# Gated linear attention block, squared-ReLU MLP and final RMS norm

A Trainium2 kernel in Tile, and a series of changes to it. Each change is traced through the code, then its result is given.

The kernel streams weight rows from HBM through `raw` tiles, and `parts` splits each into a rounded `hi` half on ScalarE and a residual `lo` half on VectorE, so that three TensorE products stand for one fp32 product. `natural` accumulates token-major results over 16 `kt` steps and `turned` accumulates feature-major keys, queries and MLP activations over 8 `kp` steps, both in PSUM banks of the `acc` tag. Other work, such as the decay gate, the scores, `attend` and the transposes in `turn`, waits in the queue `side`; `pump` pops one entry per call and `flush` empties the rest. The down projection combines 256-column blocks in a seven-product scheme for most steps and adds into `h`. Semaphores, slot reuse and same-bank order come from the framework's tracking of each tile's accesses; `issue_after` adds only an order within one engine.

## The inputs

The reference program's inputs, by name, type and shape:

~~~text
x: float32 [1, 256, 2048]
gla_norm: float32 [1, 2048]
gla_w_in: float32 [1, 2048, 6160]
gla_w_gate_up: float32 [1, 16, 1024]
gla_b_gate: float32 [1, 1024]
gla_o_norm: float32 [1, 512]
gla_w_out: float32 [1, 2048, 2048]
s5_norm: float32 [0, 2048]
s5_w_in: float32 [0, 2048, 1024]
s5_lam_re: float32 [0, 64, 64]
s5_lam_im: float32 [0, 64, 64]
s5_log_dt: float32 [0, 64]
s5_b_re: float32 [0, 64, 64, 16]
s5_b_im: float32 [0, 64, 64, 16]
s5_c_re: float32 [0, 64, 16, 64]
s5_c_im: float32 [0, 64, 16, 64]
s5_d: float32 [0, 1024]
s5_w_out: float32 [0, 1024, 4096]
mlp_norm: float32 [1, 2048]
mlp_w_up: float32 [1, 2048, 8192]
mlp_w_down: float32 [1, 8192, 2048]
final_norm: float32 [2048]
~~~

## The kernel

This version passes the check below.

~~~python
from collections import deque
from contextlib import ExitStack
import concourse.bass as bass
import concourse.tile as tile
from concourse import mybir
from concourse._compat import with_exitstack
from concourse.masks import make_identity
F32 = mybir.dt.float32
F32R = mybir.dt.float32r
AF = mybir.ActivationFunctionType
ALU = mybir.AluOpType
P = 128
T = 256
NT = T // P
D = 2048
KT = D // P
HEADS = 4
DK = 256
DV = 512
KEYW = HEADS * DK
RANK = 16
CHUNK = 64
GATE_TEMP = 16.0
HID = 8192
EPS = 1e-6
G = 1024
GT = 512
WMAX = G + RANK
SLOT = 1088
OFF = 48
ROUNDS = HID // D
WARM = 9
FINE = 3
@with_exitstack
def tile_gla_mlp(ctx, tc, x, xt, cols, w_vg, w_in, w_gate, w_out, w_up, w_down, final_norm, out):
    nc = tc.nc
    const = ctx.enter_context(tc.tile_pool(name="const", bufs=1))
    big = ctx.enter_context(tc.tile_pool(name="big", bufs=2))
    mid = ctx.enter_context(tc.tile_pool(name="mid", bufs=1))
    wpool = ctx.enter_context(tc.tile_pool(name="wpool", bufs=4))
    tmp = ctx.enter_context(tc.tile_pool(name="tmp", bufs=2))
    st = ctx.enter_context(tc.tile_pool(name="st", bufs=4))
    acc_p = ctx.enter_context(tc.tile_pool(name="acc_p", bufs=6, space=bass.MemoryType.PSUM))
    aux_p = ctx.enter_context(tc.tile_pool(name="aux_p", bufs=2, space=bass.MemoryType.PSUM))
    def acc_banks(n):
        return [acc_p.tile([P, 512], F32, tag="acc", name="acc") for _ in range(n)]
    def aux_bank():
        return aux_p.tile([P, 512], F32, tag="aux", name="aux")
    side = deque()
    def pump(n=1):
        with tc.issue_after(last_hi[0].ins), tc.issue_after(last_lo[0].ins):
            for _ in range(n):
                if side:
                    side.popleft()()
    def flush():
        while side:
            side.popleft()()
    last_load, last_hi, last_lo = [None], [None], [None]
    def slots(off=0):
        return [wpool.tile([P, SLOT], F32R, tag=i, name=i)[:, off:] for i in ("hi", "lo")]
    def parts(raw, n, to, pieces=None):
        hi, lo = to
        for s in (slice(*p) for p in pieces or [(0, n)]):
            last_hi[0] = nc.scalar.copy(hi[:, s], raw[:, s])
            last_lo[0] = nc.vector.tensor_tensor(lo[:, s], raw[:, s], hi[:, s].bitcast(F32), op=ALU.subtract)
        return hi, lo
    def weights(src, n, pieces=None, room=None, skip=0, keep=False, off=0):
        to = room or slots(off)
        raw = wpool.tile([P, WMAX], F32, tag="raw", name="raw", bufs=5)
        for s in (slice(*p) for p in pieces or [(0, n)]):
            dst = raw[:, s]
            if len(src.shape) == 3:
                dst = dst.rearrange("p (i c) -> p i c", i=2)
                last_load[0] = nc.sync.dma_start(out=dst, in_=src)
            else:
                last_load[0] = nc.sync.dma_start(out=dst, in_=src[:, s])
        both = parts(raw, n, to, pieces or [(skip, n)])
        return (raw, both) if keep else both
    def halves(o, x, w, first, last):
        n = w.shape[-1]
        for c in range(0, n, T) if n % T == 0 else (0,):
            m = slice(c, c + T) if n % T == 0 else slice(0, n)
            nc.tensor.matmul(o[:, m], x, w[:, m], start=first and c == 0, stop=last, skip_group_check=True)
    def natural(ah, al, source, n, cuts, pumps=1, ahead=None, even=(0, 8)):
        acc = acc_banks(NT * len(cuts))
        acc = [acc[t * len(cuts) : (t + 1) * len(cuts)] for t in range(NT)]
        for kt in range(KT):
            wh, wl = weights(source(kt), n, ahead and ahead(kt), off=0 if kt in even else 16)
            for t in range(NT):
                sh, sl = (a[:, kt, t * P : (t + 1) * P] for a in (ah, al))
                for i, (s, w) in enumerate(((sh, wh), (sh, wl), (sl, wh))):
                    for c, (lo, hi) in enumerate(cuts):
                        halves(acc[t][c], s, w[:, lo:hi], kt == 0 and i == 0, kt == KT - 1 and i == 2)
            if kt < KT - 1:
                pump(pumps)
        return acc
    def turned(ah, al, w, c0, even=(0, 4)):
        acc = acc_banks(GT // P // 2)
        for kp in range(KT // 2):
            wh, wl = weights(w[2 * kp * P : 2 * (kp + 1) * P, c0 : c0 + GT].rearrange("(i p) c -> p i c", p=P), 2 * GT, off=0 if kp in even else OFF)
            for i in range(2):
                kt = 2 * kp + i
                for j in range(GT // P):
                    s = slice(i * GT + j * P, i * GT + (j + 1) * P)
                    o = acc[j // 2][:, j % 2 * T : (j % 2 + 1) * T]
                    for n, (u, m) in enumerate(((wh, ah), (wh, al), (wl, ah))):
                        nc.tensor.matmul(
                            o, u[:, s], m[:, kt], start=kt == 0 and n == 0 and j % 2 == 0,
                            stop=kt == KT - 1 and n == 2, skip_group_check=True,
                        )
                if kt < KT - 1:
                    pump()
        return acc
    HALF = [(0, 512), (512, 1024)]
    def rows(w, c0, n=G, r0=0):
        return lambda kt: w[r0 + kt * P : r0 + (kt + 1) * P, c0 : c0 + n]
    colt = const.tile([P, 44], F32, name="colt")
    nc.scalar.dma_start(out=colt, in_=cols)
    g1 = lambda kt: colt[:, kt : kt + 1]
    g2 = lambda kt: colt[:, KT + kt : KT + kt + 1]
    go = lambda i: colt[:, 2 * KT + i : 2 * KT + i + 1]
    bg = lambda i: colt[:, 2 * KT + 4 + i : 2 * KT + 5 + i]
    ones = const.tile([P, P], F32, name="ones")
    nc.vector.memset(ones, 1.0)
    warm = aux_bank()
    for _ in range(WARM):
        nc.tensor.matmul(warm[:, :P], ones, ones, start=True, stop=True)
    one = const.tile([P, 1], F32, name="one")
    nc.scalar.copy(one, ones[:, :1])
    ident = const.tile([P, P], F32, name="ident")
    make_identity(nc, ident)
    mhalf = const.tile([P, 1], F32, name="mhalf")
    nc.gpsimd.memset(mhalf, -0.5)
    kab = big.tile([P, 2, 8, T], F32, tag="C", name="kab")
    zz = big.tile([P, 2, 8, T], F32, tag="C", name="zz")
    xth, xtl = (big.tile([P, KT, T], F32R, tag="A" + i, name="x" + i, bufs=1) for i in "hl")
    xv = xt.rearrange("(kt p) t -> p kt t", p=P)
    xr = zz.rearrange("p a b t -> p (a b) t")
    cuts = [(0, 264), (264, 528), (528, WMAX)]
    x_done = [0]
    x_loads = {0: 1, 1: 2, 2: 3, 3: 4, 4: 6, 5: 8, 6: 12, 8: KT}
    def input_tile(kt):
        if kt in x_loads:
            s = slice(0 if kt == 0 else x_done[0], x_loads[kt])
            nc.sync.dma_start(out=xr[:, s, :], in_=xv[:, s, :])
            x_done[0] = x_loads[kt]
        nc.scalar.activation(xth[:, kt, :], xr[:, kt, :], AF.Copy, scale=g1(kt))
        nc.vector.scalar_tensor_tensor(
            xtl[:, kt, :], xr[:, kt, :], g1(kt), xth[:, kt, :].bitcast(F32), op0=ALU.mult, op1=ALU.subtract
        )
        return cuts if kt == 0 else [(0, 528), (528, WMAX)] if kt < FINE else None
    h = const.tile([P, NT, D], F32, name="h")
    GR = 64 + RANK
    wgu = mid.tile([GR, KEYW], F32, tag="db", name="wgu")
    wgs = mid.tile([GR, KEYW], F32R, tag="qt", name="wgs")
    r1 = const.tile([P, NT], F32, name="r1")
    r1k = const.tile([P, NT], F32, name="r1k")
    def clear_gate():
        nc.gpsimd.memset(wgu, 0.0)
        nc.gpsimd.memset(gn, 0.0)
    def load_h(t, half):
        c = slice(half * G, (half + 1) * G)
        with tc.issue_after(last_load[0].ins):
            nc.sync.dma_start(out=h[:, t, c], in_=x[t * P : (t + 1) * P, c])
    def load_gate():
        for p in (0, 32, 64):
            nc.scalar.dma_start(out=wgu[p : p + RANK, :], in_=w_gate)
    ms1 = st.tile([P, NT], F32, name="ms1")
    def rsqrt(dst, ms):
        nc.gpsimd.tensor_tensor(dst, ms, mhalf, op=ALU.pow)
    def token_ssq(t):
        nc.scalar.activation(
            kab[:, 0].rearrange("p b c -> p (b c)"), h[:, t, :], AF.Square,
            accum_out=ms1[:, t : t + 1],
        )
    def token_rsqrt():
        nc.vector.tensor_scalar(ms1, ms1, 1.0 / D, EPS, op0=ALU.mult, op1=ALU.add)
        for t in range(NT):
            rsqrt(r1[:, t : t + 1], ms1[:, t : t + 1])
        nc.vector.tensor_scalar(r1k, r1, DK ** -0.5, None, op0=ALU.mult)
    def split_gate():
        nc.scalar.copy(wgs, wgu)
        nc.vector.tensor_tensor(wgs[64:GR, :], wgu[64:GR, :], wgs[64:GR, :].bitcast(F32), op=ALU.subtract)
    nothing = lambda: None
    side.extend([clear_gate] + [nothing] * 4 + [load_gate] + [nothing] * 2 + [split_gate])
    side.extend([lambda t=t, c=c: load_h(t, c) for t in range(NT) for c in range(2)])
    side.extend([lambda: token_ssq(0), lambda: (token_ssq(1), token_rsqrt())])
    vh = big.tile([P, NT, D], F32R, tag="B", name="vh")
    vl = big.tile([P, NT, D], F32R, tag="B", name="vl")
    gn = const.tile([P, NT, GR], F32, name="gn")
    def put_v(bank, n, t, c0):
        nc.scalar.activation(vh[:, t, c0 : c0 + n], bank[:, :n], AF.Copy, scale=r1[:, t : t + 1])
        nc.vector.scalar_tensor_tensor(
            vl[:, t, c0 : c0 + n], bank[:, :n], r1[:, t : t + 1],
            vh[:, t, c0 : c0 + n].bitcast(F32), op0=ALU.mult, op1=ALU.subtract,
        )
    acc = natural(xth, xtl, rows(w_vg, 0, WMAX), WMAX, cuts, ahead=input_tile)
    flush()
    for t in range(NT):
        put_v(acc[t][0], 264, t, 0)
        put_v(acc[t][1], 264, t, 264)
        put_v(acc[t][2], 496, t, 528)
        for p in (0, 32, 64):
            nc.scalar.activation(gn[:, t, p : p + RANK], acc[t][2][:, 496:512], AF.Copy, scale=r1[:, t : t + 1])
    gt = const.tile([GR, T], F32R, name="gt")
    db = None
    dq = const.tile([P, 8, 2], F32, name="dq")
    z0, z1 = (zz[:, i].rearrange("p a t -> p (a t)") for i in range(2))
    z1v = zz[:, 1].rearrange("p a (b s) -> p a b s", b=2)
    z0v = zz[:, 0].rearrange("p a (b s) -> p a b s", b=2)
    z0c = zz[:, 0].rearrange("p a (b s) -> p a b s", b=4)
    def turn_gate():
        b = aux_bank()
        for t in range(NT):
            nc.tensor.transpose(b[:GR, t * P : (t + 1) * P], gn[:, t, :], ident)
        nc.scalar.copy(gt, b[:GR, :T])
        m = slice(32, 32 + RANK)
        nc.vector.tensor_tensor(gt[m, :], b[m, :T], gt[m, :].bitcast(F32), op=ALU.subtract)
    def gate_logits(i):
        b = aux_bank()
        for j in range(2):
            c = 2 * i + j
            nc.tensor.matmul(b[:, j * T : (j + 1) * T], wgs[:, c * P : (c + 1) * P], gt, start=True, stop=True)
        for j in range(2):
            c = 2 * i + j
            o = slice(c * T, (c + 1) * T)
            s = b[:, j * T : (j + 1) * T]
            nc.scalar.activation(z0[:, o], s, AF.Abs, bias=bg(c))
            nc.vector.tensor_scalar(z1[:, o], s, bg(c), 0.0, op0=ALU.add, op1=ALU.min)
    def part(i):
        return slice(i * KEYW, (i + 1) * KEYW), slice(4 * i, 4 * i + 4)
    def gate_exp():
        nc.scalar.activation(z0, z0, AF.Exp, scale=-1.0)
    def gate_ln():
        nc.scalar.activation(z0, z0, AF.Ln, bias=1.0)
    def gate_log(i):
        o, _ = part(i)
        nc.vector.tensor_tensor(z1[:, o], z1[:, o], z0[:, o], op=ALU.subtract)
    def gate_scan(c):
        for lo, hi, before in ((0, P, 0.0), (T - CHUNK, T, 0.0), (P, T - CHUNK, zz[:, 0, c, T - 1 :])):
            nc.vector.tensor_tensor_scan(
                zz[:, 0, c, lo:hi], ones[:, : hi - lo], zz[:, 1, c, lo:hi], before, op0=ALU.mult, op1=ALU.add
            )
    def gate_spans(i):
        _, c = part(i)
        end = z0c[:, c, 1:3, CHUNK - 1 :].to_broadcast([P, 4, 2, P])
        nc.vector.tensor_tensor(z1v[:, c], end, z0v[:, c], op=ALU.subtract)
    def gate_spans_even():
        nonlocal db
        db = mid.tile([P, 8, 2, CHUNK], F32, tag="db", name="db")
        end = z0c[:, :, 0::3, CHUNK - 1 :].to_broadcast([P, 8, 2, CHUNK])
        nc.vector.tensor_tensor(db, end, z0c[:, :, 0::3, :], op=ALU.subtract)
    def gate_decays():
        nc.scalar.activation(z1, z1, AF.Exp, scale=1.0 / GATE_TEMP)
    def gate_decays_even():
        nc.scalar.activation(db, db, AF.Exp, scale=1.0 / GATE_TEMP)
        nc.scalar.activation(dq, z0v[:, :, 1, CHUNK - 1 :: CHUNK], AF.Exp, scale=1.0 / GATE_TEMP)
    gate = [turn_gate]
    gate += [lambda i=i: gate_logits(i) for i in range(4)]
    gate += [gate_exp, gate_ln]
    gate += [lambda i=i: gate_log(i) for i in range(2)]
    gate += [lambda c=c: gate_scan(c) for c in range(8)]
    gate += [lambda i=i: gate_spans(i) for i in range(2)]
    gate += [gate_spans_even, gate_decays, gate_decays_even]
    for g in gate:
        side.extend([g, nothing])
    def decay_k(c):
        kc = kab[:, 0, c].rearrange("p (b s) -> p b s", b=4)
        kb = kab[:, 1, c, :P].rearrange("p (b s) -> p b s", b=2)
        nc.vector.tensor_tensor(kb, kc[:, 0::3], db[:, c], op=ALU.mult)
        nc.vector.tensor_tensor(kab[:, 0, c], kab[:, 0, c], zz[:, 1, c], op=ALU.mult)
    for half in range(2):
        acc = turned(xth, xtl, w_in, KEYW + half * GT)
        for b in range(2):
            c0 = 4 * half + 2 * b
            nc.scalar.copy(kab[:, 0, c0 : c0 + 2], acc[b].rearrange("p (i t) -> p i t", i=2))
    side.extend([lambda c=c: decay_k(c) for c in range(8)])
    QW = T + 3 * CHUNK
    qt = mid.tile([P, 8, QW], F32, tag="qt", name="qt")
    def extend_q(c):
        nc.scalar.copy(qt[:, c, T : T + CHUNK], qt[:, c, CHUNK:P])
        nc.vector.tensor_tensor(
            qt[:, c, T + CHUNK :].rearrange("p (b s) -> p b s", b=2),
            qt[:, c, P:T].rearrange("p (b s) -> p b s", b=2),
            dq[:, c, :].unsqueeze(2).to_broadcast([P, 2, CHUNK]),
            op=ALU.mult,
        )
    for half in range(2):
        acc = turned(xth, xtl, w_in, half * GT)
        for b in range(2):
            c0 = 4 * half + 2 * b
            nc.scalar.copy(qt[:, c0 : c0 + 2, :T], acc[b].rearrange("p (i t) -> p i t", i=2))
        side.extend([lambda c=c: extend_q(c) for c in range(4 * half, 4 * half + 4)])
    ath = [None] * HEADS
    atl = [None] * HEADS
    def scores(hd):
        ba, bb = aux_bank(), aux_bank()
        c0 = 2 * hd
        def mm(o, k, q):
            for c in range(2):
                nc.tensor.matmul(o, kab[:, k[0], c0 + c, k[1] : k[1] + P], q(qt[:, c0 + c]), start=c == 0, stop=c == 1)
        mm(bb[:, P:T], (1, 0), lambda q: q[:, :T].rearrange("p (b s) -> p b s", b=4)[:, 0::3])
        mm(ba[:, CHUNK:T], (0, 0), lambda q: q[:, T:])
        mm(bb[:, :P], (0, P), lambda q: q[:, P:T])
        a_h = tmp.tile([P, 3 * P], F32R, tag="ath", name="ath", bufs=4)
        a_l = tmp.tile([P, 3 * P], F32R, tag="atl", name="atl", bufs=4)
        first, last = slice(0, CHUNK), slice(CHUNK, P)
        for t, parts, b, src, dst, n in (
            (0, slice(0, P), ba, CHUNK, CHUNK, 3 * CHUNK),
            (0, first, bb, P, 0, CHUNK),
            (1, slice(0, P), bb, 0, T, CHUNK),
            (1, last, bb, T - CHUNK, T + CHUNK, CHUNK),
        ):
            o = slice(dst, dst + n)
            nc.scalar.activation(a_h[parts, o], b[parts, src : src + n], AF.Copy, scale=r1[parts, t : t + 1])
            nc.vector.scalar_tensor_tensor(
                a_l[parts, o], b[parts, src : src + n], r1[parts, t : t + 1], a_h[parts, o].bitcast(F32),
                op0=ALU.mult, op1=ALU.subtract,
            )
        for a in (a_h, a_l):
            nc.gpsimd.memset(a[last, :CHUNK].bitcast(F32), 0.0)
            nc.gpsimd.memset(a[first, T + CHUNK :].bitcast(F32), 0.0)
        ath[hd], atl[hd] = a_h, a_l
    side.extend([lambda: None] + [lambda hd=hd: scores(hd) for hd in range(HEADS)])
    acc = natural(xth, xtl, rows(w_in, 3 * KEYW), G, HALF)
    flush()
    for t in range(NT):
        for c in range(2):
            put_v(acc[t][c], 512, t, G + 512 * c)
    on = big.tile([P, NT, D], F32, tag="C", name="on")
    def attend(hd, t):
        o = aux_bank()
        blocks = [(0, 0)] if t == 0 else [(0, P), (1, T)]
        vs = slice(hd * DV, (hd + 1) * DV)
        n = 0
        for src, lo in blocks:
            a_h, a_l = (a[hd][:, lo : lo + P] for a in (ath, atl))
            for s, v in ((a_h, vh), (a_h, vl), (a_l, vh)):
                nc.tensor.matmul(o, s, v[:, src, vs], start=n == 0, stop=n == 3 * len(blocks) - 1)
                n += 1
        ss = st.tile([P, 1], F32, tag="oss", name="oss")
        sq = tmp.tile([P, DV], F32, tag="t512", name="sq", bufs=3)
        nc.scalar.activation(sq, o, AF.Square, scale=r1k[:, t : t + 1], accum_out=ss)
        nc.vector.tensor_scalar(ss, ss, 1.0 / DV, EPS, op0=ALU.mult, op1=ALU.add)
        rs = st.tile([P, 1], F32, tag="ors", name="ors")
        rsqrt(rs, ss)
        nc.vector.tensor_scalar(on[:, t, vs], o, r1k[:, t : t + 1], rs, op0=ALU.mult, op1=ALU.mult)
    side.extend([lambda: None] + [lambda hd=hd, t=t: attend(hd, t) for hd in range(HEADS) for t in range(NT)])
    oth = otl = None
    def gate_out(acc, c0):
        for t in range(NT):
            for c in range(2):
                lo = c0 + 512 * c
                s = tmp.tile([P, 512], F32, tag="t512", name="sr", bufs=3)
                nc.scalar.activation(s, acc[t][c], AF.Silu, scale=r1[:, t : t + 1])
                nc.vector.tensor_tensor(on[:, t, lo : lo + 512], on[:, t, lo : lo + 512], s, op=ALU.mult)
    def turn(src, dh, dl, gain, q):
        b = aux_bank()
        for i in range(2):
            kt = 2 * q + i
            for t in range(NT):
                nc.tensor.transpose(b[:, i * T + t * P : i * T + (t + 1) * P], src[:, t, kt * P : (kt + 1) * P], ident)
        for i in range(2):
            kt = 2 * q + i
            s = b[:, i * T : (i + 1) * T]
            nc.scalar.activation(dh[:, kt, :], s, AF.Copy, scale=gain(kt))
            nc.vector.scalar_tensor_tensor(
                dl[:, kt, :], s, gain(kt), dh[:, kt, :].bitcast(F32), op0=ALU.mult, op1=ALU.subtract
            )
    acc = natural(xth, xtl, rows(w_in, 4 * KEYW), G, HALF)
    flush()
    gate_out(acc, 0)
    oth = big.tile([P, KT, T], F32R, tag="B", name="oth")
    otl = big.tile([P, KT, T], F32R, tag="B", name="otl")
    gain_o = lambda kt: go(kt % 4)
    side.extend([lambda: None] + [lambda q=q: turn(on, oth, otl, gain_o, q) for q in range(4)])
    acc = natural(xth, xtl, rows(w_in, 5 * KEYW), G, HALF)
    flush()
    gate_out(acc, G)
    side.extend([lambda q=q: turn(on, oth, otl, gain_o, q) for q in range(4, 8)])
    hs = const.tile([P, NT, 4], F32, name="hs")
    def add_h(acc, c0):
        for t in range(NT):
            for c in range(2):
                lo = c0 + 512 * c
                nc.vector.tensor_tensor(h[:, t, lo : lo + 512], acc[t][c], h[:, t, lo : lo + 512], op=ALU.add)
    def ssq_h(c0):
        for t in range(NT):
            for c in range(2):
                lo = c0 + 512 * c
                sq = tmp.tile([P, 512], F32, tag="t512", name="sq", bufs=3)
                nc.scalar.activation(sq, h[:, t, lo : lo + 512], AF.Square, accum_out=hs[:, t, lo // 512 : lo // 512 + 1])
    acc = natural(oth, otl, rows(w_out, 0), G, HALF)
    flush()
    add_h(acc, 0)
    hth, htl = (big.tile([P, KT, T], F32R, tag="A" + i, name="h" + i, bufs=1) for i in "hl")
    side.extend([lambda: None] + [lambda q=q: turn(h, hth, htl, g2, q) for q in range(4)])
    side.append(lambda: ssq_h(0))
    acc = natural(oth, otl, rows(w_out, G), G, HALF)
    flush()
    add_h(acc, G)
    side.extend([lambda q=q: turn(h, hth, htl, g2, q) for q in range(4, 8)])
    r2 = const.tile([P, NT], F32, name="r2")
    def scale2():
        ssq_h(G)
        ms2 = st.tile([P, NT], F32, name="ms2")
        nc.vector.reduce_sum(ms2, hs, axis=mybir.AxisListType.X)
        nc.vector.tensor_scalar(ms2, ms2, 1.0 / D, EPS, op0=ALU.mult, op1=ALU.add)
        for t in range(NT):
            rsqrt(r2[:, t : t + 1], ms2[:, t : t + 1])
    def scale2_row():
        b = aux_bank()
        for t in range(NT):
            d = tmp.tile([P, P], F32, tag="t512", name="diag", bufs=3)
            nc.vector.tensor_scalar(d, ident, r2[:, t : t + 1], None, op0=ALU.mult)
            nc.tensor.matmul(b[:, t * P : (t + 1) * P], ones, d, start=True, stop=True)
        nc.scalar.copy(r2row, b[:, :T])
    side.extend([scale2, nothing, scale2_row])
    A11, A12, A21, A22, S3, S1, S2, S4 = range(8)
    KP = KT // 2
    work = mid.tile([P, 3 * G + T], F32, tag="qt", name="work")
    r2row = work[:, 3 * G :]
    work = work[:, : 3 * G].rearrange("p (b c) -> p b c", b=3)
    ends = mid.tile([P, 4, T], F32, tag="db", name="ends")
    def up(r, q, act):
        acc = turned(hth, htl, w_up, r * D + q * GT, even=() if r else (0, 4) if q == 0 else (0,))
        flush()
        f = work[:, 2].rearrange("p (f s) -> p f s", f=8)
        for b in range(2):
            s = tmp.tile([P, 2, T], F32, tag="t512", name="su", bufs=3)
            nc.vector.scalar_tensor_tensor(
                s, acc[b].rearrange("p (i t) -> p i t", i=2), 0.0, r2row.unsqueeze(1).to_broadcast([P, 2, T]),
                op0=ALU.max, op1=ALU.mult,
            )
            nc.scalar.activation(
                f[:, :4].rearrange("p (t i) s -> p i t s", t=2), s.rearrange("p i (t s) -> p i t s", t=2), AF.Square
            )
            sub = lambda o, x, y: nc.vector.tensor_tensor(o, x, y, op=ALU.subtract)
            sub(f[:, S3 : S1 + 1], f[:, A21 : A21 + 1].to_broadcast([P, 2, P]), f[:, A11 : A22 + 1 : 3])
            sub(f[:, S2], f[:, A11], f[:, S1])
            sub(f[:, S4], f[:, A12], f[:, S2])
            oh, ol = (act[q][:, b, i].rearrange("p f s -> p (f s)") for i in range(2))
            nc.scalar.copy(oh, work[:, 2])
            nc.vector.tensor_tensor(ol, work[:, 2], oh.bitcast(F32), op=ALU.subtract)
    def stationary(act, kp, f):
        return [act[kp // 2][:, kp % 2, i, f] for i in range(2)]
    def take(bank, t, lo, n):
        nc.vector.tensor_tensor(h[:, t, lo : lo + n], bank, h[:, t, lo : lo + n], op=ALU.add)
    PLAIN = (0, 1)
    def down(r, half, act):
        c0 = half * G
        plain = [aux_bank(), aux_bank()] if half == 0 else acc_banks(2)
        b32, b74 = acc_banks(2) if half == 0 else [aux_bank(), aux_bank()]
        b16, b50 = acc_banks(2)
        left, right = slice(0, T), slice(T, 2 * T)
        used = set()
        def product(bank, o, a, w, m, last):
            for i, (x, y) in enumerate(((0, 0), (0, 1), (1, 0))):
                halves(bank[:, o], a[x], w[y][:, m], bank.name not in used, last and i == 2)
                used.add(bank.name)
        for kp in range(KP):
            last = kp == KP - 1
            at = lambda f: stationary(act, kp, f)
            w = rows(w_down, c0, G, r * D)
            blocks = lambda i, wi: [
                product(plain[t], slice(0, 512), at((A11, A21)[t] + i), wi, slice(512, G), last and i == 1) for t in range(NT)
            ]
            if kp in PLAIN:
                for i in range(2):
                    wi = weights(w(2 * kp + i), G)
                    blocks(i, wi)
                    product(b32, slice(0, 512), at(A11 + i), wi, slice(0, 512), False)
                    product(b50, right, at(A21 + i), wi, left, False)
                    product(b74, right, at(A21 + i), wi, right, False)
                    pump()
                continue
            raw0, w0 = weights(w(2 * kp), G, skip=T, keep=True)
            product(b16, left, at(A11), w0, right, last)
            blocks(0, w0)
            pump()
            raw1, w1 = weights(w(2 * kp + 1), G, keep=True)
            u = work[:, kp % 2].rearrange("p (f s) -> p f s", f=4)
            add = lambda o, x, y: nc.vector.tensor_tensor(o, x, y, op=ALU.add)
            add(u[:, 0], raw0[:, left], raw0[:, right])
            add(u[:, 1], raw0[:, left], raw1[:, left])
            add(u[:, 2], u[:, 0], raw1[:, left])
            add(u[:, 3], u[:, 2], raw1[:, right])
            wu = parts(work[:, kp % 2], G, slots())
            product(b32, right, at(A12), w1, right, last)
            product(b32, left, at(S4), w1, left, last)
            blocks(1, w1)
            product(b50, left, at(S1), wu, slice(0, T), last)
            product(b74, left, at(S3), wu, slice(T, 2 * T), last)
            product(b16, right, at(S2), wu, slice(2 * T, 3 * T), last)
            product(b74, right, at(A22), wu, slice(3 * T, G), last)
            if not last:
                pump()
        flush()
        for t in range(NT):
            take(plain[t], t, c0 + 512, 512)
        tt = lambda o, x, y: nc.vector.tensor_tensor(o, x, y, op=ALU.subtract)
        nc.scalar.copy(ends[:, 1], b16[:, left])
        tt(ends[:, 3], ends[:, 1], b16[:, right])
        tt(ends[:, 0], b50[:, left], ends[:, 3])
        tt(ends[:, 2], ends[:, 3], b74[:, left])
        take(b32, 0, c0, 512)
        take(b74, 1, c0, 512)
        take(b50[:, right], 1, c0, T)
        for t in range(NT):
            hv = h[:, t, c0 : c0 + 512].rearrange("p (i s) -> p i s", i=2)
            nc.vector.tensor_tensor(hv, hv, ends[:, 0 : t + 2 : t + 1], op=ALU.add)
    for r in range(ROUNDS):
        act = [big.tile([P, 4 * G + 64], F32R, tag="BC"[q // 2], name="act")[:, OFF:-16] for q in range(D // GT)]
        act = [a.rearrange("p (b i f s) -> p b i f s", b=2, i=2, f=8) for a in act]
        for q in range(D // GT):
            up(r, q, act)
        down(r, 0, act)
        if r < ROUNDS - 1:
            down(r, 1, act)
    fb = mid.tile([P, D], F32, tag="qt", name="fb")
    nc.scalar.dma_start(out=fb, in_=final_norm.unsqueeze(0).to_broadcast([P, D]))
    hf = big.tile([P, NT, D], F32, tag="Ah", name="hf", bufs=1)
    fs = const.tile([P, NT, 6], F32, name="fs")
    n_fs = [0] * NT
    def finish(t, lo, n):
        sq = tmp.tile([P, 512], F32, tag="t512", name="sqf", bufs=3)
        nc.scalar.activation(sq[:, :n], h[:, t, lo : lo + n], AF.Square, accum_out=fs[:, t, n_fs[t] : n_fs[t] + 1])
        n_fs[t] += 1
        nc.vector.tensor_tensor(hf[:, t, lo : lo + n], h[:, t, lo : lo + n], fb[:, lo : lo + n], op=ALU.mult)
    side.extend([nothing] * 2 + [lambda t=t, c=c: finish(t, 512 * c, 512) for t in range(NT) for c in range(2)])
    cuts = [HALF, [(0, 512), (512, 768), (768, 1024)]]
    acc = [acc_banks(len(cuts[t])) for t in range(NT)]
    LAST, ROOM = 6, 2
    room = big.tile([P, 2, ROOM, G], F32R, tag="Al", name="room", bufs=1)
    def last_step(kt, w, t, c):
        lo, hi = cuts[t][c]
        a = stationary(act, kt // 2, 2 * t + kt % 2)
        for i, (x, y) in enumerate(((0, 0), (0, 1), (1, 0))):
            halves(acc[t][c], a[x], w[y][:, lo:hi], kt == 0 and i == 0, kt == KT - 1 and i == 2)
    held = []
    for kt in range(KT):
        k = kt - KT + ROOM
        w = weights(rows(w_down, G, G, (ROUNDS - 1) * D)(kt), G, room=k >= 0 and [room[:, i, k, :] for i in range(2)])
        if kt < KT - LAST:
            for t in range(NT):
                for c in range(len(cuts[t])):
                    last_step(kt, w, t, c)
            pump()
        else:
            held.append((kt, w))
    flush()
    for t in range(NT):
        for c, (lo, hi) in enumerate(cuts[t]):
            for kt, w in held:
                last_step(kt, w, t, c)
            if hi == G:
                some = st.tile([P, 1], F32, tag="some", name="some")
                nc.vector.reduce_sum(some, fs[:, t, : n_fs[t]], axis=mybir.AxisListType.X)
                nc.vector.tensor_scalar(some, some, 1.0 / D, EPS, op0=ALU.mult, op1=ALU.add)
            take(acc[t][c][:, : hi - lo], t, G + lo, hi - lo)
            finish(t, G + lo, hi - lo)
        sf = st.tile([P, 1], F32, tag="sf", name="sf")
        nc.vector.tensor_scalar(sf, fs[:, t, n_fs[t] - 1 : n_fs[t]], 1.0 / D, some, op0=ALU.mult, op1=ALU.add)
        rf = st.tile([P, 1], F32, tag="rf", name="rf")
        rsqrt(rf, sf)
        for on_act, lo, hi in ((0, 0, 512), (1, 1280, 1664), (0, 512, 1024), (1, 1664, 2048), (0, 1024, 1280)):
            s = hf[:, t, lo:hi]
            if on_act:
                nc.scalar.activation(s, s, AF.Copy, scale=rf)
            else:
                nc.vector.tensor_scalar(s, s, rf, None, op0=ALU.mult)
            (nc.scalar if on_act else nc.sync).dma_start(out=out[t * P : (t + 1) * P, lo:hi], in_=s)
def kernel(**inputs):
    import numpy as _np
    import concourse.bacc as _bacc
    import concourse.tile as _tile
    from concourse import mybir as _mybir
    from concourse.bass_utils import run_bass_kernel_spmd as _run
    def of(name):
        return _np.asarray(inputs[name])
    order = [0, 1, 3, 2]
    x = of("x").reshape(-1, CHUNK, D)[order].reshape(T, D)
    w_in = of("gla_w_in").reshape(D, -1)
    cols = [of(n).reshape(-1, P) for n in ("gla_norm", "mlp_norm", "gla_o_norm", "gla_b_gate")]
    given = {
        "x": x,
        "xt": x.T,
        "cols": _np.concatenate(cols).T,
        "w_vg": _np.concatenate([w_in[:, 2 * KEYW : 3 * KEYW], w_in[:, 6 * KEYW :]], axis=1),
        "w_in": w_in,
        "w_gate": of("gla_w_gate_up").reshape(RANK, KEYW),
        "w_out": of("gla_w_out").reshape(D, D),
        "w_up": of("mlp_w_up").reshape(D, HID),
        "w_down": of("mlp_w_down").reshape(HID, D),
        "final_norm": of("final_norm").reshape(D),
    }
    nc = _bacc.Bacc("TRN2", target_bir_lowering=False, num_devices=1)
    arrays, args = {}, []
    for name, a in given.items():
        a = _np.ascontiguousarray(a)
        arrays[f"in_{name}"] = a
        args.append(nc.dram_tensor(f"in_{name}", a.shape, _mybir.dt.from_np(a.dtype), kind="ExternalInput").ap())
    args.append(nc.dram_tensor("out_0", (T, D), _mybir.dt.float32, kind="ExternalOutput").ap())
    with _tile.TileContext(nc, schedule_with_timeline_sim=True) as tc:
        tile_gla_mlp(tc, *args)
    r = _run(nc, [arrays], core_ids=[0])
    return r.results[0]["out_0"].reshape(-1, CHUNK, D)[order].reshape(1, T, D)
~~~

## The check

Each version is built for the chip and then run in the instruction-level simulator with its race detector on. The run must end, and the outputs must be finite and agree with the reference within bounds. A version can fail by a data race (a PSUM bank conflict among them), a semaphore race, a deadlock, NaN or inf, wrong values, a read of memory that it has not written, or a refusal by the build. The simulator fills memory that was never written with NaN and refuses most reads of bytes that still belong to an earlier tile. Tile gives a tile its slot at its first write; tiles of one tag take their slots in the order in which the code first writes them, while other ready work may be reordered; a deadlock over slots is found when the kernel is built.

## Change 1, to the kernel above

~~~diff
--- before.py
+++ after.py
@@ -94,7 +94,7 @@
             if kt < KT - 1:
                 pump(pumps)
         return acc
-    def turned(ah, al, w, c0, even=(0, 4)):
+    def turned(ah, al, w, c0, even=(0,)):
         acc = acc_banks(GT // P // 2)
         for kp in range(KT // 2):
             wh, wl = weights(w[2 * kp * P : 2 * (kp + 1) * P, c0 : c0 + GT].rearrange("(i p) c -> p i c", p=P), 2 * GT, off=0 if kp in even else OFF)
~~~

The default of `even` in `turned` goes from `(0, 4)` to `(0,)`, so in the key and query projections the split weights of `kp == 4` start at column `OFF` of their `hi` and `lo` slots. Two things are to be checked: whether `2 * GT` columns starting at `OFF` stay inside `SLOT`, and whether `parts` writes exactly the columns that the `u[:, s]` slices read.

`weights` calls `slots(off)`, which returns `wpool.tile([P, SLOT], F32R, tag=i, name=i)[:, off:]` for `hi` and `lo`. With `OFF` = 48 that view has 1088 − 48 = 1040 columns. `turned` fills `2 * GT` = 1024 of them, so `kp == 4` occupies slot columns 48 to 1071, and 16 columns of the slot remain behind it.

`turned` passes neither `pieces` nor `skip`, so `parts` gets the single piece `(0, 1024)`. ScalarE writes columns 0 to 1023 of `hi` and VectorE the same columns of `lo`, both through the offset view. The slices `s` start at `i * GT + j * P` with `i` up to 1 and `j` up to 3. These eight slices of 128 cover 0 to 1023 of `wh` and `wl`, the same two views that `parts` filled.

Each matmul depends on the tracked write of the tile it reads, so it waits for the split. The calls in `up` pass their own `even`; the new default reaches the four key and query passes, and there every column read is a column written.

Verdict: it passes the check.

Result: the version passed the check.

## Change 2, to the kernel above

~~~diff
--- before.py
+++ after.py
@@ -85,7 +85,7 @@
         acc = acc_banks(NT * len(cuts))
         acc = [acc[t * len(cuts) : (t + 1) * len(cuts)] for t in range(NT)]
         for kt in range(KT):
-            wh, wl = weights(source(kt), n, ahead and ahead(kt), off=0 if kt in even else 16)
+            wh, wl = weights(source(kt), n, ahead and ahead(kt), off=OFF if kt in even else 0)
             for t in range(NT):
                 sh, sl = (a[:, kt, t * P : (t + 1) * P] for a in (ah, al))
                 for i, (s, w) in enumerate(((sh, wh), (sh, wl), (sl, wh))):
~~~

In `natural` the split weights now start at column `OFF` of their slots for `kt` in `even` and at column 0 otherwise, where they started at 0 and 16. Two things are to be checked: whether the matmuls in `halves` read only columns that `parts` wrote through the same view, and whether the widest load, `WMAX` columns from `OFF`, ends inside `SLOT`.

`weights` takes `to = room or slots(off)` once, hands that pair to `parts` and returns it. The `wh` and `wl` of the matmuls are therefore the views that the split wrote. In the first `natural` call the pieces are the three `cuts` at `kt` 0, then `(0, 528)` and `(528, WMAX)` at `kt` 1 and 2, then `(0, 1040)`. Each set covers columns 0 to 1039. The matmuls read 0–264, 264–528 and 528–1040; `halves` issues the 264-wide cuts whole and the 512-wide one as two runs of 256. In the other calls `n` is `G`: the split writes 0 to 1023 and `HALF` reads 0–512 and 512–1024.

`WMAX` is 1024 + 16 = 1040. From `OFF` = 48 the last column is 48 + 1039 = 1087, and `SLOT` = 1088, so the widest load ends exactly at the end of its slot. From offset 0 it ends at column 1039. Both views stay inside the tile, and the matmuls read only split columns.

Verdict: it passes the check.

Result: the version passed the check.

## Change 3, on top of change 2

~~~diff
--- before.py
+++ after.py
@@ -27,7 +27,9 @@
 GT = 512
 WMAX = G + RANK
 SLOT = 1088
-OFF = 48
+OFF = 16
+WRAP = 16
+ROW = 288
 ROUNDS = HID // D
 WARM = 9
 FINE = 3
@@ -94,7 +96,7 @@
             if kt < KT - 1:
                 pump(pumps)
         return acc
-    def turned(ah, al, w, c0, even=(0, 4)):
+    def turned(ah, al, w, c0, even=(0,)):
         acc = acc_banks(GT // P // 2)
         for kp in range(KT // 2):
             wh, wl = weights(w[2 * kp * P : 2 * (kp + 1) * P, c0 : c0 + GT].rearrange("(i p) c -> p i c", p=P), 2 * GT, off=0 if kp in even else OFF)
@@ -133,10 +135,22 @@
     nc.gpsimd.memset(mhalf, -0.5)
     kab = big.tile([P, 2, 8, T], F32, tag="C", name="kab")
     zz = big.tile([P, 2, 8, T], F32, tag="C", name="zz")
-    xth, xtl = (big.tile([P, KT, T], F32R, tag="A" + i, name="x" + i, bufs=1) for i in "hl")
+    xth, xtl = (
+        big.tile([P, KT * ROW + 32], F32R, tag="A" + i, name="x" + i, bufs=1)[:, OFF : OFF + KT * ROW]
+        .rearrange("p (k t) -> p k t", t=ROW)
+        for i in "hl"
+    )
+    xts = [a[:, :, WRAP : WRAP + T] for a in (xth, xtl)]
+    def wrap_input():
+        nc.scalar.copy(xth[:, :, T : T + WRAP], xth[:, :, :WRAP].bitcast(F32))
+        nc.vector.tensor_copy(xtl[:, :, T : T + WRAP], xtl[:, :, :WRAP].bitcast(F32))
+    def from_bank(dst, bank):
+        b = bank.rearrange("p (i t) -> p i t", i=2)
+        nc.scalar.copy(dst[:, :, WRAP:T], b[:, :, : T - WRAP])
+        nc.vector.tensor_copy(dst[:, :, :WRAP], b[:, :, T - WRAP :])
     xv = xt.rearrange("(kt p) t -> p kt t", p=P)
     xr = zz.rearrange("p a b t -> p (a b) t")
-    cuts = [(0, 264), (264, 528), (528, WMAX)]
+    cuts = [(0, 512), (512, 768), (768, WMAX)]
     x_done = [0]
     x_loads = {0: 1, 1: 2, 2: 3, 3: 4, 4: 6, 5: 8, 6: 12, 8: KT}
     def input_tile(kt):
@@ -144,11 +158,11 @@
             s = slice(0 if kt == 0 else x_done[0], x_loads[kt])
             nc.sync.dma_start(out=xr[:, s, :], in_=xv[:, s, :])
             x_done[0] = x_loads[kt]
-        nc.scalar.activation(xth[:, kt, :], xr[:, kt, :], AF.Copy, scale=g1(kt))
+        nc.scalar.activation(xth[:, kt, :T], xr[:, kt, :], AF.Copy, scale=g1(kt))
         nc.vector.scalar_tensor_tensor(
-            xtl[:, kt, :], xr[:, kt, :], g1(kt), xth[:, kt, :].bitcast(F32), op0=ALU.mult, op1=ALU.subtract
+            xtl[:, kt, :T], xr[:, kt, :], g1(kt), xth[:, kt, :T].bitcast(F32), op0=ALU.mult, op1=ALU.subtract
         )
-        return cuts if kt == 0 else [(0, 528), (528, WMAX)] if kt < FINE else None
+        return [(0, 256), (256, 512), cuts[1], cuts[2]] if kt == 0 else [(0, 512), (512, WMAX)] if kt < FINE else None
     h = const.tile([P, NT, D], F32, name="h")
     GR = 64 + RANK
     wgu = mid.tile([GR, KEYW], F32, tag="db", name="wgu")
@@ -184,7 +198,7 @@
     nothing = lambda: None
     side.extend([clear_gate] + [nothing] * 4 + [load_gate] + [nothing] * 2 + [split_gate])
     side.extend([lambda t=t, c=c: load_h(t, c) for t in range(NT) for c in range(2)])
-    side.extend([lambda: token_ssq(0), lambda: (token_ssq(1), token_rsqrt())])
+    side.extend([lambda: token_ssq(0), lambda: (token_ssq(1), token_rsqrt(), wrap_input())])
     vh = big.tile([P, NT, D], F32R, tag="B", name="vh")
     vl = big.tile([P, NT, D], F32R, tag="B", name="vl")
     gn = const.tile([P, NT, GR], F32, name="gn")
@@ -197,11 +211,11 @@
     acc = natural(xth, xtl, rows(w_vg, 0, WMAX), WMAX, cuts, ahead=input_tile)
     flush()
     for t in range(NT):
-        put_v(acc[t][0], 264, t, 0)
-        put_v(acc[t][1], 264, t, 264)
-        put_v(acc[t][2], 496, t, 528)
+        put_v(acc[t][0], 512, t, 0)
+        put_v(acc[t][1], 256, t, 512)
+        put_v(acc[t][2], 256, t, 768)
         for p in (0, 32, 64):
-            nc.scalar.activation(gn[:, t, p : p + RANK], acc[t][2][:, 496:512], AF.Copy, scale=r1[:, t : t + 1])
+            nc.scalar.activation(gn[:, t, p : p + RANK], acc[t][2][:, T : T + RANK], AF.Copy, scale=r1[:, t : t + 1])
     gt = const.tile([GR, T], F32R, name="gt")
     db = None
     dq = const.tile([P, 8, 2], F32, name="dq")
@@ -270,10 +284,10 @@
         nc.vector.tensor_tensor(kb, kc[:, 0::3], db[:, c], op=ALU.mult)
         nc.vector.tensor_tensor(kab[:, 0, c], kab[:, 0, c], zz[:, 1, c], op=ALU.mult)
     for half in range(2):
-        acc = turned(xth, xtl, w_in, KEYW + half * GT)
+        acc = turned(*xts, w_in, KEYW + half * GT)
         for b in range(2):
             c0 = 4 * half + 2 * b
-            nc.scalar.copy(kab[:, 0, c0 : c0 + 2], acc[b].rearrange("p (i t) -> p i t", i=2))
+            from_bank(kab[:, 0, c0 : c0 + 2], acc[b])
     side.extend([lambda c=c: decay_k(c) for c in range(8)])
     QW = T + 3 * CHUNK
     qt = mid.tile([P, 8, QW], F32, tag="qt", name="qt")
@@ -286,10 +300,10 @@
             op=ALU.mult,
         )
     for half in range(2):
-        acc = turned(xth, xtl, w_in, half * GT)
+        acc = turned(*xts, w_in, half * GT)
         for b in range(2):
             c0 = 4 * half + 2 * b
-            nc.scalar.copy(qt[:, c0 : c0 + 2, :T], acc[b].rearrange("p (i t) -> p i t", i=2))
+            from_bank(qt[:, c0 : c0 + 2], acc[b])
         side.extend([lambda c=c: extend_q(c) for c in range(4 * half, 4 * half + 4)])
     ath = [None] * HEADS
     atl = [None] * HEADS
@@ -370,8 +384,10 @@
     acc = natural(xth, xtl, rows(w_in, 4 * KEYW), G, HALF)
     flush()
     gate_out(acc, 0)
-    oth = big.tile([P, KT, T], F32R, tag="B", name="oth")
-    otl = big.tile([P, KT, T], F32R, tag="B", name="otl")
+    oth, otl = (
+        big.tile([P, KT * T + 32], F32R, tag="B", name="ot" + i)[:, OFF : OFF + KT * T].rearrange("p (k t) -> p k t", t=T)
+        for i in "hl"
+    )
     gain_o = lambda kt: go(kt % 4)
     side.extend([lambda: None] + [lambda q=q: turn(on, oth, otl, gain_o, q) for q in range(4)])
     acc = natural(xth, xtl, rows(w_in, 5 * KEYW), G, HALF)
@@ -510,7 +526,7 @@
             hv = h[:, t, c0 : c0 + 512].rearrange("p (i s) -> p i s", i=2)
             nc.vector.tensor_tensor(hv, hv, ends[:, 0 : t + 2 : t + 1], op=ALU.add)
     for r in range(ROUNDS):
-        act = [big.tile([P, 4 * G + 64], F32R, tag="BC"[q // 2], name="act")[:, OFF:-16] for q in range(D // GT)]
+        act = [big.tile([P, 4 * G + 32], F32R, tag="BC"[q // 2], name="act")[:, OFF:-16] for q in range(D // GT)]
         act = [a.rearrange("p (b i f s) -> p b i f s", b=2, i=2, f=8) for a in act]
         for q in range(D // GT):
             up(r, q, act)
@@ -594,7 +610,7 @@
         "w_down": of("mlp_w_down").reshape(HID, D),
         "final_norm": of("final_norm").reshape(D),
     }
-    nc = _bacc.Bacc("TRN2", target_bir_lowering=False, num_devices=1)
+    nc = _bacc.Bacc("TRN2", target_bir_lowering=False, num_devices=1, dynamic_dma_scratch_size=4096)
     arrays, args = {}, []
     for name, a in given.items():
         a = _np.ascontiguousarray(a)
~~~

The change widens the rows of `xth` and `xtl`, has a queued `wrap_input` copy 16 leading tokens behind each row, feeds `turned` rotated views that `from_bank` restores, and alters cuts, offsets, tile sizes and DMA scratch. Two things are to be checked: whether `from_bank` returns every column to its token, and whether `input_tile` has written all `KT` rows before the `side` entry calling `wrap_input` is popped.

`xts` takes columns 16 to 271 of each row: tokens 16–255, then the repeated tokens 0–15. `from_bank` puts bank columns 0–239 at `dst[:, :, WRAP:T]` and 240–255 at `dst[:, :, :WRAP]`, so every column goes to its token.

Before the first `natural`, `side` holds 9 entries up to `split_gate`, 4 of `load_h` and 2 token entries; `wrap_input()` is in the 15th. `natural` pumps once for each `kt` from 0 to 14, so that entry is popped at `kt` = 14. `input_tile` has then been called for rows 0 to 14; row 15 follows in the next trip. `nc.vector.tensor_copy(xtl[:, :, T : T + WRAP], xtl[:, :, :WRAP].bitcast(F32))` spans all 16 rows, waits for no write of `xtl` traced after it, and reads 16 columns of row 15 of `xtl` that are still unwritten.

The ScalarE copy has the same gap in `xth`, but shares its engine with the 2048-column passes of `token_ssq`. The VectorE copy needs no data from those, so it may be issued earlier, and its gap can be met first. A chip would carry stale values into the keys and queries.

Verdict: it reads memory that it has not written, or goes out of bounds.

Result: the version read memory that it had not written, or went out of bounds.

~~~text
RuntimeError: Attempt to read data for sbuf tensor xl_105 (id: 14) accessed memory that's partially uninitialized
~~~

## Change 4, to the kernel above

~~~diff
--- before.py
+++ after.py
@@ -336,7 +336,7 @@
         for src, lo in blocks:
             a_h, a_l = (a[hd][:, lo : lo + P] for a in (ath, atl))
             for s, v in ((a_h, vh), (a_h, vl), (a_l, vh)):
-                nc.tensor.matmul(o, s, v[:, src, vs], start=n == 0, stop=n == 3 * len(blocks) - 1)
+                halves(o, s, v[:, src, vs], n == 0, n == 3 * len(blocks) - 1)
                 n += 1
         ss = st.tile([P, 1], F32, tag="oss", name="oss")
         sq = tmp.tile([P, DV], F32, tag="t512", name="sq", bufs=3)
~~~

In `attend` each product of scores and values is issued through `halves` as two 256-column matmuls instead of one 512-column matmul. Two things are to be checked: whether the second half of `o`, which never gets `start`, overwrites rather than adds to old PSUM contents on its first product, and whether the `first` and `last` arguments mark one accumulation group per bank over all blocks.

`o` is one aux bank of 512 fp32 columns, 2 KiB. `halves` sees n = 512, a multiple of `T`, and issues columns 0–255 and then 256–511 with `start=first and c == 0`. The stationary `s` has 128 columns, so the starting matmul writes all four quadrants. The Trainium skill's page "PSUM — Partial Sum Buffer" states that such a matmul clears the written-bits of the whole bank on the quadrants it writes, and that a matmul without the flag overwrites where the bit is clear and adds where it is set. Columns 256–511 therefore overwrite on the first product, and both halves add from the second on. Accesses to one bank of a tile keep their traced order.

`n` rises once per product, outside `halves`. For `t` = 0 there is one block and `n` runs 0 to 2; for `t` = 1 there are two blocks and `n` runs 0 to 5. `first` is true only at 0 and `last` only at `3 * len(blocks) - 1`, so each bank holds one group over all its blocks. The `Square` read of `o` depends on all 6 or 12 matmuls.

Verdict: it passes the check.

Result: the version passed the check.

## Change 5, on top of change 1

~~~diff
--- before.py
+++ after.py
@@ -27,7 +27,9 @@
 GT = 512
 WMAX = G + RANK
 SLOT = 1088
-OFF = 48
+OFF = 16
+WRAP = 16
+ROW = 288
 ROUNDS = HID // D
 WARM = 9
 FINE = 3
@@ -133,10 +135,22 @@
     nc.gpsimd.memset(mhalf, -0.5)
     kab = big.tile([P, 2, 8, T], F32, tag="C", name="kab")
     zz = big.tile([P, 2, 8, T], F32, tag="C", name="zz")
-    xth, xtl = (big.tile([P, KT, T], F32R, tag="A" + i, name="x" + i, bufs=1) for i in "hl")
+    xth, xtl = (
+        big.tile([P, KT * ROW + 32], F32R, tag="A" + i, name="x" + i, bufs=1)[:, OFF : OFF + KT * ROW]
+        .rearrange("p (k t) -> p k t", t=ROW)
+        for i in "hl"
+    )
+    xts = [a[:, :, WRAP : WRAP + T] for a in (xth, xtl)]
+    def wrap_input():
+        nc.scalar.copy(xth[:, :, T : T + WRAP], xth[:, :, :WRAP].bitcast(F32))
+        nc.vector.tensor_copy(xtl[:, :, T : T + WRAP], xtl[:, :, :WRAP].bitcast(F32))
+    def from_bank(dst, bank):
+        b = bank.rearrange("p (i t) -> p i t", i=2)
+        nc.scalar.copy(dst[:, :, WRAP:T], b[:, :, : T - WRAP])
+        nc.vector.tensor_copy(dst[:, :, :WRAP], b[:, :, T - WRAP :])
     xv = xt.rearrange("(kt p) t -> p kt t", p=P)
     xr = zz.rearrange("p a b t -> p (a b) t")
-    cuts = [(0, 264), (264, 528), (528, WMAX)]
+    cuts = [(0, 512), (512, 768), (768, WMAX)]
     x_done = [0]
     x_loads = {0: 1, 1: 2, 2: 3, 3: 4, 4: 6, 5: 8, 6: 12, 8: KT}
     def input_tile(kt):
@@ -144,11 +158,11 @@
             s = slice(0 if kt == 0 else x_done[0], x_loads[kt])
             nc.sync.dma_start(out=xr[:, s, :], in_=xv[:, s, :])
             x_done[0] = x_loads[kt]
-        nc.scalar.activation(xth[:, kt, :], xr[:, kt, :], AF.Copy, scale=g1(kt))
+        nc.scalar.activation(xth[:, kt, :T], xr[:, kt, :], AF.Copy, scale=g1(kt))
         nc.vector.scalar_tensor_tensor(
-            xtl[:, kt, :], xr[:, kt, :], g1(kt), xth[:, kt, :].bitcast(F32), op0=ALU.mult, op1=ALU.subtract
+            xtl[:, kt, :T], xr[:, kt, :], g1(kt), xth[:, kt, :T].bitcast(F32), op0=ALU.mult, op1=ALU.subtract
         )
-        return cuts if kt == 0 else [(0, 528), (528, WMAX)] if kt < FINE else None
+        return [(0, 256), (256, 512), cuts[1], cuts[2]] if kt == 0 else [(0, 512), (512, WMAX)] if kt < FINE else None
     h = const.tile([P, NT, D], F32, name="h")
     GR = 64 + RANK
     wgu = mid.tile([GR, KEYW], F32, tag="db", name="wgu")
@@ -196,12 +210,13 @@
         )
     acc = natural(xth, xtl, rows(w_vg, 0, WMAX), WMAX, cuts, ahead=input_tile)
     flush()
+    wrap_input()
     for t in range(NT):
-        put_v(acc[t][0], 264, t, 0)
-        put_v(acc[t][1], 264, t, 264)
-        put_v(acc[t][2], 496, t, 528)
+        put_v(acc[t][0], 512, t, 0)
+        put_v(acc[t][1], 256, t, 512)
+        put_v(acc[t][2], 256, t, 768)
         for p in (0, 32, 64):
-            nc.scalar.activation(gn[:, t, p : p + RANK], acc[t][2][:, 496:512], AF.Copy, scale=r1[:, t : t + 1])
+            nc.scalar.activation(gn[:, t, p : p + RANK], acc[t][2][:, T : T + RANK], AF.Copy, scale=r1[:, t : t + 1])
     gt = const.tile([GR, T], F32R, name="gt")
     db = None
     dq = const.tile([P, 8, 2], F32, name="dq")
@@ -270,10 +285,10 @@
         nc.vector.tensor_tensor(kb, kc[:, 0::3], db[:, c], op=ALU.mult)
         nc.vector.tensor_tensor(kab[:, 0, c], kab[:, 0, c], zz[:, 1, c], op=ALU.mult)
     for half in range(2):
-        acc = turned(xth, xtl, w_in, KEYW + half * GT)
+        acc = turned(*xts, w_in, KEYW + half * GT)
         for b in range(2):
             c0 = 4 * half + 2 * b
-            nc.scalar.copy(kab[:, 0, c0 : c0 + 2], acc[b].rearrange("p (i t) -> p i t", i=2))
+            from_bank(kab[:, 0, c0 : c0 + 2], acc[b])
     side.extend([lambda c=c: decay_k(c) for c in range(8)])
     QW = T + 3 * CHUNK
     qt = mid.tile([P, 8, QW], F32, tag="qt", name="qt")
@@ -286,10 +301,10 @@
             op=ALU.mult,
         )
     for half in range(2):
-        acc = turned(xth, xtl, w_in, half * GT)
+        acc = turned(*xts, w_in, half * GT)
         for b in range(2):
             c0 = 4 * half + 2 * b
-            nc.scalar.copy(qt[:, c0 : c0 + 2, :T], acc[b].rearrange("p (i t) -> p i t", i=2))
+            from_bank(qt[:, c0 : c0 + 2], acc[b])
         side.extend([lambda c=c: extend_q(c) for c in range(4 * half, 4 * half + 4)])
     ath = [None] * HEADS
     atl = [None] * HEADS
@@ -370,8 +385,10 @@
     acc = natural(xth, xtl, rows(w_in, 4 * KEYW), G, HALF)
     flush()
     gate_out(acc, 0)
-    oth = big.tile([P, KT, T], F32R, tag="B", name="oth")
-    otl = big.tile([P, KT, T], F32R, tag="B", name="otl")
+    oth, otl = (
+        big.tile([P, KT * T + 32], F32R, tag="B", name="ot" + i)[:, OFF : OFF + KT * T].rearrange("p (k t) -> p k t", t=T)
+        for i in "hl"
+    )
     gain_o = lambda kt: go(kt % 4)
     side.extend([lambda: None] + [lambda q=q: turn(on, oth, otl, gain_o, q) for q in range(4)])
     acc = natural(xth, xtl, rows(w_in, 5 * KEYW), G, HALF)
@@ -510,7 +527,7 @@
             hv = h[:, t, c0 : c0 + 512].rearrange("p (i s) -> p i s", i=2)
             nc.vector.tensor_tensor(hv, hv, ends[:, 0 : t + 2 : t + 1], op=ALU.add)
     for r in range(ROUNDS):
-        act = [big.tile([P, 4 * G + 64], F32R, tag="BC"[q // 2], name="act")[:, OFF:-16] for q in range(D // GT)]
+        act = [big.tile([P, 4 * G + 32], F32R, tag="BC"[q // 2], name="act")[:, OFF:-16] for q in range(D // GT)]
         act = [a.rearrange("p (b i f s) -> p b i f s", b=2, i=2, f=8) for a in act]
         for q in range(D // GT):
             up(r, q, act)
@@ -594,7 +611,7 @@
         "w_down": of("mlp_w_down").reshape(HID, D),
         "final_norm": of("final_norm").reshape(D),
     }
-    nc = _bacc.Bacc("TRN2", target_bir_lowering=False, num_devices=1)
+    nc = _bacc.Bacc("TRN2", target_bir_lowering=False, num_devices=1, dynamic_dma_scratch_size=4096)
     arrays, args = {}, []
     for name, a in given.items():
         a = _np.ascontiguousarray(a)
~~~

The change widens the rows of `xth` and `xtl`, calls `wrap_input` after `flush()` to repeat 16 leading tokens, feeds `turned` rotated views that `from_bank` restores, and alters cuts, offsets, tile sizes and DMA scratch. Two things are to be checked: whether `wrap_input` and `from_bank` together give `kab` and `qt` every token in its place, and whether the resized tiles fit in SBUF.

`wrap_input()` stands after `flush()`, when `natural` has called `input_tile` for `kt` 0 to 15, so both copies depend on 16 written rows. They fill columns 256–271 with tokens 0–15. `xts` reads columns 16–271, so output column j of `turned` is token j + 16 below 240 and token j − 240 from there. `from_bank` sends bank columns 0–239 to 16–255 and 240–255 to 0–15, which restores token order in `kab` and `qt`.

Per partition, tags `B` and `C` have two slots each, sized by `act` at 4128 × 4 = 16,512 bytes. `Ah` and `Al` have one each, (16 × 288 + 32) × 4 = 18,560 bytes, so `big` takes 103,168. `wpool` takes 55,616, `mid` and `tmp` 18,432 each, `const` and `st` about 20,500: about 216,100 together. The Trainium skill's page "SBUF — State Buffer" gives 224 KiB less the descriptor scratch. With `dynamic_dma_scratch_size=4096` that leaves 225,280 bytes, and the tiles fit. The kernel's `dma_start` calls are all on `nc.sync` or `nc.scalar`, whose descriptors do not use that scratch. With the new cuts the third bank holds columns 768–1039: 256 of values for `put_v` and the gate's 16 at `T : T + RANK`. `[:, OFF:-16]` keeps 4096 columns of `act`, as its `rearrange` needs.

Verdict: it passes the check.

Result: the version passed the check.

## Change 6, on top of change 5

~~~diff
--- before.py
+++ after.py
@@ -87,7 +87,7 @@
         acc = acc_banks(NT * len(cuts))
         acc = [acc[t * len(cuts) : (t + 1) * len(cuts)] for t in range(NT)]
         for kt in range(KT):
-            wh, wl = weights(source(kt), n, ahead and ahead(kt), off=0 if kt in even else 16)
+            wh, wl = weights(source(kt), n, ahead and ahead(kt), off=OFF if kt in even else 0)
             for t in range(NT):
                 sh, sl = (a[:, kt, t * P : (t + 1) * P] for a in (ah, al))
                 for i, (s, w) in enumerate(((sh, wh), (sh, wl), (sl, wh))):
@@ -351,7 +351,7 @@
         for src, lo in blocks:
             a_h, a_l = (a[hd][:, lo : lo + P] for a in (ath, atl))
             for s, v in ((a_h, vh), (a_h, vl), (a_l, vh)):
-                nc.tensor.matmul(o, s, v[:, src, vs], start=n == 0, stop=n == 3 * len(blocks) - 1)
+                halves(o, s, v[:, src, vs], n == 0, n == 3 * len(blocks) - 1)
                 n += 1
         ss = st.tile([P, 1], F32, tag="oss", name="oss")
         sq = tmp.tile([P, DV], F32, tag="t512", name="sq", bufs=3)
~~~

In `natural` the split weights start at `OFF` for `kt` in `even` and at 0 otherwise, and `attend` issues its products through `halves` as two 256-column matmuls. Two things are to be checked: whether the half of `o` without `start` begins on cleared written-bits, and whether `WMAX` columns from `OFF` stay inside `SLOT` with `parts` and the matmuls using one view.

In `attend`, `o` is a 512-column fp32 bank. `halves` issues columns 0–255 and then 256–511, and `start=first and c == 0` is true for one matmul per bank: the first half at `n == 0`. By the Trainium skill's page "PSUM — Partial Sum Buffer", that matmul clears the written-bits of the whole 2 KiB bank on every quadrant it writes. `s` has 128 columns, so this is all four quadrants. The second half comes next in the kept same-bank order, finds its bits clear and overwrites; the products that follow find both halves set and add.

In `natural`, `OFF` is 16, so `slots(off)` gives a view of 1088 − 16 = 1072 columns. `WMAX` = 1040 columns end at slot column 1055. `weights` passes this pair to `parts` and returns the same pair as `wh` and `wl`. The pieces cover 0–1039 in the first call and 0–1023 in the others. The cuts 0–512, 512–768 and 768–1040, and the two of `HALF`, read exactly those ranges, so each column read was split first.

Verdict: it passes the check.

Result: the version passed the check.

## Change 7, on top of change 5

~~~diff
--- before.py
+++ after.py
@@ -87,7 +87,7 @@
         acc = acc_banks(NT * len(cuts))
         acc = [acc[t * len(cuts) : (t + 1) * len(cuts)] for t in range(NT)]
         for kt in range(KT):
-            wh, wl = weights(source(kt), n, ahead and ahead(kt), off=0 if kt in even else 16)
+            wh, wl = weights(source(kt), n, ahead and ahead(kt), off=OFF if kt in even else 0)
             for t in range(NT):
                 sh, sl = (a[:, kt, t * P : (t + 1) * P] for a in (ah, al))
                 for i, (s, w) in enumerate(((sh, wh), (sh, wl), (sl, wh))):
@@ -385,10 +385,8 @@
     acc = natural(xth, xtl, rows(w_in, 4 * KEYW), G, HALF)
     flush()
     gate_out(acc, 0)
-    oth, otl = (
-        big.tile([P, KT * T + 32], F32R, tag="B", name="ot" + i)[:, OFF : OFF + KT * T].rearrange("p (k t) -> p k t", t=T)
-        for i in "hl"
-    )
+    oth = big.tile([P, KT, T], F32R, tag="B", name="oth")
+    otl = big.tile([P, KT, T], F32R, tag="B", name="otl")
     gain_o = lambda kt: go(kt % 4)
     side.extend([lambda: None] + [lambda q=q: turn(on, oth, otl, gain_o, q) for q in range(4)])
     acc = natural(xth, xtl, rows(w_in, 5 * KEYW), G, HALF)
~~~

In `natural` the weight offsets become `OFF` for `kt` in `even` and 0 otherwise, and `oth` and `otl` become plain `[P, KT, T]` tiles without padding or offset. Two things are to be checked: whether `oth` and `otl` take their tag `B` slots only after the last reads of `vh` and `vl`, and whether each weight view in `natural` stays inside `SLOT` and is fully written before use.

`vh` and `vl` hold the two slots of tag `B`. `attend` reads them in eight `side` entries queued behind one empty entry: nine entries against the 15 pumps of the `natural` call on `4 * KEYW`, which `flush()` follows. `oth` and `otl` are first written in `turn`, queued after that `flush()` and popped during the call on `5 * KEYW`. A slot is granted at first write, and the release of an old tile depends on all its accessors, so `turn` waits for the last `attend` matmul on `vh` or `vl`. Those matmuls take `ath`, `atl` and the values, all made earlier, so they finish without `oth`. The plain tile needs 16 × 256 × 4 = 16,384 bytes of a slot sized 16,512 by `act`.

With `OFF` = 16 the widest view in `natural` ends at 16 + 1040 = 1056 of `SLOT` = 1088; at offset 0 it ends at 1040. `parts` and the matmuls use the one pair that `weights` returns. The pieces cover 0–1039 in the first call and 0–1023 in the others, so every column in the cuts is written before its matmul.

Verdict: it passes the check.

Result: the version passed the check.

## Change 8, on top of change 5

~~~diff
--- before.py
+++ after.py
@@ -87,7 +87,7 @@
         acc = acc_banks(NT * len(cuts))
         acc = [acc[t * len(cuts) : (t + 1) * len(cuts)] for t in range(NT)]
         for kt in range(KT):
-            wh, wl = weights(source(kt), n, ahead and ahead(kt), off=0 if kt in even else 16)
+            wh, wl = weights(source(kt), n, ahead and ahead(kt), off=OFF if kt in even else 0)
             for t in range(NT):
                 sh, sl = (a[:, kt, t * P : (t + 1) * P] for a in (ah, al))
                 for i, (s, w) in enumerate(((sh, wh), (sh, wl), (sl, wh))):
@@ -351,7 +351,7 @@
         for src, lo in blocks:
             a_h, a_l = (a[hd][:, lo : lo + P] for a in (ath, atl))
             for s, v in ((a_h, vh), (a_h, vl), (a_l, vh)):
-                nc.tensor.matmul(o, s, v[:, src, vs], start=n == 0, stop=n == 3 * len(blocks) - 1)
+                halves(o, s, v[:, src, vs], n == 0, n == 3 * len(blocks) - 1)
                 n += 1
         ss = st.tile([P, 1], F32, tag="oss", name="oss")
         sq = tmp.tile([P, DV], F32, tag="t512", name="sq", bufs=3)
@@ -385,10 +385,8 @@
     acc = natural(xth, xtl, rows(w_in, 4 * KEYW), G, HALF)
     flush()
     gate_out(acc, 0)
-    oth, otl = (
-        big.tile([P, KT * T + 32], F32R, tag="B", name="ot" + i)[:, OFF : OFF + KT * T].rearrange("p (k t) -> p k t", t=T)
-        for i in "hl"
-    )
+    oth = big.tile([P, KT, T], F32R, tag="B", name="oth")
+    otl = big.tile([P, KT, T], F32R, tag="B", name="otl")
     gain_o = lambda kt: go(kt % 4)
     side.extend([lambda: None] + [lambda q=q: turn(on, oth, otl, gain_o, q) for q in range(4)])
     acc = natural(xth, xtl, rows(w_in, 5 * KEYW), G, HALF)
~~~

The change starts the weights in `natural` at `OFF` for `kt` in `even` and at 0 otherwise, routes the products in `attend` through `halves`, and makes `oth` and `otl` plain `[P, KT, T]` tiles. Two things are to be checked: whether `oth` and `otl` reuse the `B` slots only after `attend` has read `vh` and `vl`, and whether the half of `o` without `start` begins on cleared written-bits.

The two slots of tag `B` belong to `vh` and `vl` until every accessor of them is done. Their readers in `attend` are eight entries behind one empty one in `side`, popped by the 15 pumps of the `natural` call on `4 * KEYW` and its `flush()`. The first writes to `oth` and `otl` come in `turn`, queued after that `flush()`. A slot is granted at first write, so these writes wait for the `attend` matmuls, whose own inputs were all made earlier. A `[P, KT, T]` tile is 16,384 bytes, within the 16,512 that `act` sets for the tag.

`halves` gives `start` to columns 0–255 of `o` at `n == 0` and to nothing else in the bank. On trn2 that flag clears the written-bits of the full 2 KiB bank on all four quadrants, since `s` has 128 columns. Columns 256–511 follow in kept same-bank order and overwrite; later products add in both halves.

The weights in `natural` end at 16 + 1040 = 1056 of `SLOT` = 1088, written and read through one view.

Verdict: it passes the check.

Result: the version passed the check.
